# A change to a kernel

A Trainium2 kernel in raw Bass. Each change is traced through the code before it is run; then its result is given, and at the end why.

## The inputs

From the reference program:

~~~python
D_MODEL = 1024
BATCH = 1
SEQ = 1024
DEPTH = 2
GRID_W = 64
CTX_LEN = 256
N_MIXERS = 2
D_RNN = 1024
RG_HEADS = 8
RG_BLOCK = D_RNN // RG_HEADS
RG_CONV = 4
RG_C = 8.0
POOL_WINDOWS = (2, 4, 8, 16)
N_POOL_GROUPS = len(POOL_WINDOWS)
POOL_GROUP = D_MODEL // N_POOL_GROUPS
D_FF = 3 * D_MODEL
FFN_CONV = 3
N_MOD = 6
N_RG_LAYERS = (DEPTH + 1) // 2
N_POOL_LAYERS = DEPTH // 2
EPS = 1e-6
kernel_name = "hybrid_rglru_pool_dit_trunk"
_drawn_inputs = setup_inputs
def setup_inputs(seed: int = 0) -> dict:
    key = jax.random.key(seed)
    ks = iter(jax.random.split(key, 32))
    f32 = jnp.float32
    def nrm(shape, scale):
        return jax.random.normal(next(ks), shape, f32) * scale
    a0 = jax.random.uniform(next(ks), (N_RG_LAYERS, 2, D_RNN), f32, 0.9, 0.999)
    return {
        "x": nrm((BATCH, SEQ, D_MODEL), 1.0),
        "c": nrm((BATCH, D_MODEL), 1.0),
        "ctx": nrm((BATCH, CTX_LEN, D_MODEL), 1.0),
        "c_ctx": nrm((D_MODEL,), 1.0),
        "ada_w": nrm((DEPTH, D_MODEL, N_MOD * D_MODEL), 0.5 * D_MODEL ** -0.5),
        "ada_b": nrm((DEPTH, N_MOD * D_MODEL), 0.01),
        "norm_pre_mix": 1.0 + nrm((DEPTH, D_MODEL), 0.05),
        "norm_post_mix": 1.0 + nrm((DEPTH, D_MODEL), 0.05),
        "norm_pre_ffn": 1.0 + nrm((DEPTH, D_MODEL), 0.05),
        "norm_post_ffn": 1.0 + nrm((DEPTH, D_MODEL), 0.05),
        "rg_w_in": nrm((N_RG_LAYERS, D_MODEL, 2 * D_RNN), D_MODEL ** -0.5),
        "rg_conv_w": nrm((N_RG_LAYERS, RG_CONV, D_RNN), RG_CONV ** -0.5),
        "rg_conv_b": nrm((N_RG_LAYERS, D_RNN), 0.01),
        "rg_gate_a_w": nrm((N_RG_LAYERS, 2, RG_HEADS, RG_BLOCK, RG_BLOCK), RG_BLOCK ** -0.5),
        "rg_gate_a_b": nrm((N_RG_LAYERS, 2, D_RNN), 0.01),
        "rg_gate_x_w": nrm((N_RG_LAYERS, 2, RG_HEADS, RG_BLOCK, RG_BLOCK), RG_BLOCK ** -0.5),
        "rg_gate_x_b": nrm((N_RG_LAYERS, 2, D_RNN), 0.01),
        "rg_lambda": jnp.log(a0) - jnp.log1p(-a0),
        "rg_w_out": nrm((N_RG_LAYERS, D_RNN, D_MODEL), D_RNN ** -0.5),
        "pool_w": nrm((N_POOL_LAYERS, N_POOL_GROUPS, POOL_GROUP, POOL_GROUP), POOL_GROUP ** -0.5),
        "pool_b": nrm((N_POOL_LAYERS, D_MODEL), 0.01),
        "pool_scale": 1.0 + nrm((N_POOL_LAYERS, D_MODEL), 0.1),
        "ffn_w_up": nrm((DEPTH, D_MODEL, 2 * D_FF), D_MODEL ** -0.5),
        "ffn_conv_w": nrm((DEPTH, FFN_CONV, D_FF), FFN_CONV ** -0.5),
        "ffn_conv_b": nrm((DEPTH, D_FF), 0.01),
        "ffn_w_down": nrm((DEPTH, D_FF, D_MODEL), D_FF ** -0.5),
    }
def setup_inputs(seed=0):
    import zlib
    import numpy as np
    out = dict(_drawn_inputs(seed))
    spreads = {}
    factors = {'ctx': 4.244,
     'norm_post_mix': 2.679,
     'norm_post_ffn': 2.917,
     'rg_conv_b': 6.093,
     'rg_gate_a_b': 39.289,
     'rg_gate_x_b': 23.543,
     'pool_b': 8.0,
     'ffn_conv_b': 8.0}
    for name, (base, spread) in spreads.items():
        noise = np.random.default_rng([zlib.crc32(name.encode()), seed]).standard_normal(out[name].shape)
        drawn = base * np.exp(spread * noise) if base else spread * noise
        out[name] = __import__('jax').numpy.asarray(drawn.astype(out[name].dtype))
    for name, factor in factors.items():
        out[name] = (out[name] * factor).astype(out[name].dtype)
    return out
~~~

## The kernel

This version passes the check below. Parts that the changes do not touch are left out, as marked.

~~~python
from contextlib import ExitStack
import concourse.bass as bass
from concourse import mybir
P = 128
D = 1024
T = 1024
NC_ = 256
KT = D // P
HF = 512
NH = 8
FJ = 3 * D // P
GW = 64
# ... lines 13 to 38 left out
def build_trunk(nc, xT, ctxT, params, ada, wA, wB, wC, gatew, poolw, poolcnt, ident_in, outT):
    with ExitStack() as top:
# ... lines 41 to 57 left out
        raw = {"A": rawA, "B": sb("rawB", [P, D]), "C": rawC}
        W_hi = {s: sb(f"W{s}_hi", [P, D], F32R) for s in "ABC"}
        W_lo = {"A": sb("WA_lo", [P, D], F32R), "B": sb("WB_lo", [P, D], F32R), "C": WC_lo}
# ... lines 61 to 90 left out
        X, = overlay(64, ("X", [P, KT, T]))
# ... lines 92 to 128 left out
        def ready_at(name, t, first=False):
            return nth(READY_FIRST if first else READY_ORDER, name, t)
        def unit_at(s, L, j=0):
            return N_STD + (2 * L + j if s == "A" else L)
        def raw_at(s, L, j=0):
# ... lines 134 to 161 left out
        t_raw, t_hi, t_lo, t4_lo = sem("t_raw"), sem("t_hi"), sem("t_lo"), sem("t4_lo")
# ... lines 163 to 192 left out
        scan_ctx, scan_done, ysum_made, gy_made = sem("scan_ctx"), sem("scan_done"), sem("ysum_made"), sem("gy_made")
        u_evac, tap_done, conv_a, conv_done = sem("u_evac"), sem("tap_done"), sem("conv_a"), sem("conv_done")
        gelu_done, f_mul, f_hi, f_ready = sem("gelu_done"), sem("f_mul"), sem("f_hi"), sem("f_ready")
        d_done, d_added, d_copied = sem("d_done"), sem("d_added"), sem("d_copied")
        tile_affine, band_step, band_ready = sem("tile_affine"), sem("band_step"), sem("band_ready")
        cols_full, cols_made = sem("cnt_cols_full"), sem("cnt_cols_made")
        cols_step, cols_ready = sem("cnt_cols_step"), sem("cnt_cols_ready")
        z_done, zt_hi, zt_lo = sem("z_done"), sem("zt_hi"), sem("zt_lo")
        cdiag_step, pool_evac, pool_biased = sem("cnt_diag_made"), sem("pool_evac"), sem("pool_biased")
        last_mul, last_hi, last_ready = sem("last_f_mul"), sem("last_f_hi"), sem("last_f_ready")
        cnt_full = [sem(f"cnt_full{g}") for g in range(4)]
        poolw_full, pool_mm, out_done = sem("poolw_full"), sem("pool_mm"), sem("out_done")
        block = top.enter_context(nc.Block())
        def col(name, n=0, w=1):
            c = _COLS[name] + n
            return par[:, bass.ds(c, w)]
        def flat(banks):
            return banks.rearrange("p a b -> p (a b)")
        def hs(h):
            return slice(h * HF, h * HF + HF)
        H_BASE = {0: 0, 1: 16, 2: 32, 4: 48}
        GATED = [(h, k) for h in range(2) for k in range(KT - 1)] + [(0, KT - 1), (1, KT - 1)]
        LO_POOL = [(0, 0), (0, 1), (1, 0), (1, 1), (1, 2)]
        LO_DVE = [(0, k) for k in range(2, KT)] + [(1, k) for k in range(3, KT)]
        def gated_at(h, k):
            return H_BASE[1] + GATED.index((h, k)) + 1
        FILL = {0: 0, 1: 2, 3: 4}
        AFFINE_BASE = {0: 0, 1: 8, 3: 16}
        BOX_TILES = (6, 7, 4, 5, 2, 3, 0, 1) + tuple(range(KT))
        def cnt_diag(n):
            b = n % 6
            return (W_hi["C"][:], spare[:, 0:D], spare[:, D:2 * D])[b // 2][:, b % 2 * HF:b % 2 * HF + HF]
        def form(q, h):
            if (q, h) == (4, 0):
# ... lines 227 to 240 stand in the diff
        def odds_to(q, h):
            return adds_to(q, h, 0, 2)
        def both_to(q, h):
            return trees_to(q, h)
        def trees_to(q, h):
            return sum(form(n, h) == "tree" for n in range(q))
        def square_slot(q, h, p):
            if q in (1, 2):
                return (sq1, sq2)[q - 1][:, p], 0
            if q in (4, 6) and h == 0:
                return (sq4[:, p % 4] if q == 4 else sq6[:, p]), 0
            if q % 2 == 0 and q:
                return (acc + tuple(S))[p % 4], p // 4 * HF
            return acc[p] if p < 2 else S[p % 2], h * HF
        def square_cols(q, h, p):
            src, at = square_slot(q, h, p)
            return src[:, at:at + HF]
        def ssq_bank(q, h):
            return 2 if q in (3, 7) else 6 + h if q == 4 else 4 + h
        def rb_bank(q, h):
            return 3 if q in (3, 7) and h == 0 else 6 + h
        def wait_h(eng, fill, h, k):
            eng.wait_ge(h_ready[k % 2], 8 * (fill // 2) + 4 * h + k // 2 + 1)
        def wait_new(eng, i, h, m):
            eng.wait_ge(x_new[m % 2], 8 * i + 4 * h + m // 2 + 1)
        @block.sync
        def _(sp_):
            def load_raw(s, n):
                if not (isinstance(n, int) and n == 0):
                    sp_.wait_ge(w_ready[s], n)
                if s != "C" and isinstance(n, int) and n >= NH + REPEATED:
                    n -= REPEATED
                sp_.dma_start(raw[s][:], {"A": wA, "B": wB, "C": wC}[s][n]).then_inc(raw_full[s], 16)
# ... lines 274 to 331 left out
            for n in range(NH + 2, N_STD + 1):
                load_raw("A", n)
                load_raw("B", n)
                if n == NH + 4:
                    sp_.wait_ge(gy_made, NH)
                    for i in range(4):
                        load_x(i, X, res_full)
# ... lines 339 to 344 left out
            def save_x(i, h):
                for q in range(4):
                    wait_new(sp_, i, h, 2 * q)
                    wait_new(sp_, i, h, 2 * q + 1)
                    sp_.dma_start(outT[:, 2 * q:2 * q + 2, hs(h)], X[:, 2 * q:2 * q + 2, hs(h)])\
                       .then_inc(x_saved[q // 2], 16)
            def reload_x(L):
# ... lines 352 to 354 left out
                for h in range(2):
                    for q in range(4):
                        sp_.dma_start(X[:, 2 * q:2 * q + 2, hs(h)], outT[:, 2 * q:2 * q + 2, hs(h)])\
# ... lines 358 to 420 left out
            for h in range(2):
                for m in range(KT):
                    wait_new(sp_, 3, h, m)
                    sp_.dma_start(outT[:, m, hs(h)], X[:, m, hs(h)]).then_inc(out_done, 16)
            sp_.wait_ge(out_done, 16 * 2 * KT)
        @block.tensor
        def _(pe):
# ... lines 428 to 471 left out
            def square_sums(q, h):
                last, total = square_slot(q, h, KT - 1), square_slot(q, h, 0)
                kind = form(q, h)
                if kind == "chain":
                    end = chain_end(q, h)
                    if q % 2 == 0:
                        for p in range(end, KT):
                            pe.wait_ge(sq_made[h], 8 * q + p + 1)
                            column_sums(q, h, *square_slot(q, h, p), p == end, False)
                    pe.wait_ge(sum_even[h], evens_to(q + 1, h))
                    column_sums(q, h, *total, q == 1 or end == KT, q != 1 or end == KT)
                    if q == 1 and end < KT:
                        pe.wait_ge(sq_made[h], 8 * q + KT)
                        column_sums(q, h, *last, False, True)
                elif kind == "late":
                    for n in range(4):
                        if n < 2:
                            pe.wait_ge((sum_even, sum_odd)[n][h], (evens_to, odds_to)[n](q + 1, h))
                        else:
                            pe.wait_ge(sq_made[h], 8 * q + n + 5)
                        column_sums(q, h, *square_slot(q, h, n if n < 2 else n + 4), n == 0, n == 3)
                elif kind == "tree":
                    pe.wait_ge(sum_last[h], trees_to(q + 1, h))
                    column_sums(q, h, *total, True, True)
                else:
                    pe.wait_ge(acc_copied, 1)
                    column_sums(q, h, *total, True, True)
# ... lines 499 to 510 left out
            def norm(q, h):
                square_sums(q, h)
# ... lines 513 to 600 left out
            for m in range(KT):
# ... lines 602 to 604 left out
                for k in range(KT):
# ... lines 606 to 610 left out
                    if (m, k) == (1, 3):
                        square_sums(1, 0)
                    if (m, k) == (1, 7):
                        spread(1, 0)
                    if (m, k) == (5, 5):
                        square_sums(2, 0)
# ... lines 617 to 645 left out
            def down_last(L):
# ... lines 647 to 665 left out
                for n in range(6, 2 * KT):
# ... lines 667 to 673 left out
                    if n == 9:
                        square_sums(q, 0)
                    if n == 11:
                        spread(q, 0)
                square_sums(q, 1)
# ... lines 679 to 708 left out
                else:
                    pe.wait_ge(d_added, d_count(L, 8 * (c - 1)))
                if L == 0 and not first:
                    pe.wait_ge(ada_added, NH + j)
                    ada_columns(4 * NH + 2 * j - 2, 2, ps[:, 0, 0:2])
                quarter("S4", t, first)
                quarter("S1", t, first)
                pe.wait_ge(t1_made, t)
                quarter("S2", t, first)
                pe.wait_ge(up_added, added_at("u0", t))
                quarter("S3", t, first)
                pe.wait_ge(up_added, added_at("u2", t))
                quarter("22", t, first)
                if not last:
                    down(L, j - 1)
            def first_pair(L, h):
                a, b, c = ("A", AB01), ("B", AB45), ("C", AB23)
                joint = 6 if h else 0 if L == 0 else KT
                order = [(u, k) for k in range(joint) for u in (a, b)]
                order += [(u, k) for u in (a, b) for k in range(joint, KT)]
                order += [(c, k) for k in range(KT)]
                for (s, banks), k in order:
                    if k == 0 and s == "C":
                        pe.wait_ge(extra_ready, L + 2)
                        if L == 0:
                            pe.wait_ge(y_evac, 2 * KT)
                    elif k == 0:
                        pe.wait_ge(w_ready[s], unit_at(s, L) + 1)
                    wait_h(pe, 2 + 2 * L, h, k)
                    if (L, h, s) == (0, 0, "A"):
                        if k == 0:
                            pe.wait_ge(y_evac, KT + 5)
                        if k == 3:
# ... lines 742 to 748 stand in the diff
                        mm.then_inc(extra_done if s == "C" else unit_done[s], 1)
            def ffn(L):
                first_pair(L, 0)
                if L == 0:
                    pe.wait_ge(cols_full, 16)
                    pe.matmul(ps[:, 6, 8:8 + 4 * KT], cnt_row[0:4 * KT], ident[0:4 * KT, 0:4 * KT],
                              start=True, stop=True).then_inc(cols_made, 1)
                    ada_columns(4 * NH + 2, 2, ps[:, 6, 0:2])
                norm(2 + 4 * L, 1)
                first_pair(L, 1)
                pe.wait_ge(w_ready["A"], unit_at("A", L, 1) + 1)
                if L == 0:
                    pe.wait_ge(ada_added, NH + 2)
                for k in range(KT):
                    mm = product("A", k * P, [piece(AB67, H_hi, H_lo, k, h) for h in range(2)], k == 0, k == KT - 1)
                mm.then_inc(unit_done["A"], 1)
                if L == 0:
                    pe.wait_ge(u_evac, 2)
                    ada_direct(ps[:, 3, 0:2])
                down(L, 0)
                ffn_step(L, 2)
                with pe.Fori(3, FJ - 1) as j:
                    ffn_step(L, j)
                ffn_step(L, FJ - 1)
                down_last(L)
            ffn(0)
            add_squares(4, 0, range(2, KT))
            norm(4, 0)
            def z_tile(i, hook=False):
                b = 2 * (i % 3)
                if i == 0:
                    pe.wait_ge(poolw_full, 16)
                if i >= 3:
                    pe.wait_ge(zt_lo, i - 2)
# ... lines 783 to 800 left out
                if n >= 4:
                    pe.wait_ge(pool_evac, n - 3)
                if n % 2 == 0:
                    pe.wait_ge(cdiag_step, n // 2 + 1)
                own = range(4 * h, 4 * h + 4)
                def less_count(z, i, **flags):
                    c = (i - 4 * h) * P
                    return pe.matmul(out[:, c:c + P], z[:, i, mt * P:mt * P + P], cnt_diag(n // 2)[:, c:c + P],
                                     **flags)
                for i in own:
                    less_count(ZT_hi, i, start=i == 4 * h, stop=False)
                for i in range(KT):
                    first = 2 * i - w // 2 + 1
                    r0, r1 = max(first, 8 * h), min(first + w + 1, 8 * h + 8)
                    if r0 >= r1:
                        continue
                    at = BAND_AT[g] + (r0 - first) * GW
                    for z in (ZT_hi, ZT_lo):
                        pe.matmul(out[:, (r0 - 8 * h) * GW:(r1 - 8 * h) * GW], z[:, i, mt * P:mt * P + P],
                                  band[:, at:at + (r1 - r0) * GW], start=False, stop=False)
                for i in own:
                    mm = less_count(ZT_lo, i, start=False, stop=i == own[-1])
                mm.then_inc(pool_mm, 1)
            for i in range(3):
                z_tile(i)
            square_sums(4, 1)
            z_tile(3, hook=True)
            for i in range(4, KT):
                z_tile(i)
            for n in range(2 * KT):
                window_sums(n)
                if n == 9:
                    square_sums(5, 0)
                if n == 10:
# ... lines 835 to 841 stand in the diff
            A = act.activation
            def round_hi(s, n):
                act.wait_ge(raw_full[s], 16 * n + 16)
                if not (isinstance(n, int) and n == 0):
                    act.wait_ge(unit_done[s], n)
                A(W_hi[s][:], raw[s][:], ACT.Copy).then_inc(w_hi[s], 1)
            def round_down(L, j):
                n = DN * L + j
                act.wait_ge(raw_full["C"], 16 * n + 16)
                if not (isinstance(n, int) and n == 0):
                    act.wait_ge(d_done, 8 * (FJ * L + j))
                A(W_hi["C"][:], raw["C"][:], ACT.Copy).then_inc(w_hi["C"], 1)
            def round_op(name, L, j):
                t = step_at(L, j)
                dst, _, at = OPS[name]
                if name in ("S1", "S2", "S4"):
                    act.wait_ge(made, made_at(name, t))
                    src, src_at = So_raw, at
                else:
                    s = "A" if name[0] == "1" else "B"
                    src, src_at = raw[s], at
                    act.wait_ge(raw_full[s], 16 * raw_at(s, L, j) + 16)
                    if name == "S3":
                        act.wait_ge(made, made_at("S3", t))
                    if isinstance(j, int) and j == 2:
                        act.wait_ge(unit_done[s], unit_at(s, L, 1) + 1)
                    else:
                        act.wait_ge(op_done, done_at(name, t - 1))
                A(dst[:, at:at + HF], src[:, src_at:src_at + HF], ACT.Copy).then_inc(op_hi, 1)
            def square(q, h, p, src, scale=1.0, bias=0.0):
                if q in (1, 2):
                    if h == 1 and p == 0:
                        act.wait_ge(ssq_done[0], q + 1)
                elif q in (4, 6):
# ... lines 876 to 889 left out
            def fill_h(i, L, ffn_part, h, ks=range(KT)):
                for k in ks:
# ... lines 892 to 1010 left out
            def squares_x(q, i, h, ms):
                for m in ms:
                    wait_new(act, i, h, m)
                    square(q, h, m, X[:, m, hs(h)])
            def fill_ffn(L, h, ks=range(KT)):
                act.wait_ge(coef_ready, 2 + 2 * L)
                fill_h(1 + 2 * L, L, 1, h, ks)
            for m in range(KT):
# ... lines 1019 to 1022 left out
                if m == 5:
                    fill_ffn(0, 0, (0, 1))
                if m == 6:
                    fill_ffn(0, 0, (4, 5))
# ... lines 1027 to 1029 left out
                if m == KT - 1:
                    fill_ffn(0, 0, (6, 7))
# ... lines 1032 to 1040 left out
                if m == 5:
                    fill_ffn(0, 0, (2, 3))
# ... lines 1043 to 1046 left out
            fill_ffn(0, 1)
            def round_t(L, n):
                for k in range(KT // 2):
                    act.wait_ge(t_raw, 16 * L + (0, 8, 4, 12)[n] + k + 1)
# ... lines 1051 to 1056 left out
                A(S[0][:], S[0][:], ACT.Gelu_apprx_tanh).then_inc(gelu_done, 1)
            def copy_p1(t):
                act.wait_ge(op_done, done_at("11", t))
                if isinstance(t, int) and t % UP == 1:
                    act.wait_ge(t4_lo, 4 * (t // UP) + 4)
                if not (isinstance(t, int) and t == 1):
                    act.wait_ge(up_added, added_at("u2", t - 1))
                A(t1[:], ps[:, OUT["11"]], ACT.Copy).then_inc(t1_made, 1)
            def copy_u(L, j, banks):
                if j:
                    act.wait_ge(extra_done, L + 1)
                else:
                    act.wait_ge(unit_done["A"], unit_at("A", L) + 1)
                if FJ * L + j:
                    act.wait_ge(conv_done, FJ * L + j)
                A(Ub[:, 1:T + 1], flat(banks), ACT.Copy).then_inc(u_evac, 1)
                act.wait_ge(u_evac, 2 * L + j + 1)
                if j:
                    act.wait_ge(f_mul, DN * L + j)
                tap(L, j)
            def round_f(L, j):
                act.wait_ge(f_mul, DN * L + j + 1)
                A(F_hi[:], S[1][:], ACT.Copy).then_inc(f_hi, 1)
            def ffn_first(L):
                round_second(L)
                copy_u(L, 0, AB01)
                round_t(L, 0)
                gelu(L, 0)
                round_t(L, 2)
                round_f(L, 0)
                round_down(L, 0)
                copy_u(L, 1, AB23)
                round_t(L, 1)
                if L == 0:
# ... lines 1091 to 1102 stand in the diff
                gelu(L, 1)
                copy_down(L, 7)
                act.wait_ge(unit_done["A"], unit_at("A", L, 1) + 1)
                round_t(L, 3)
                for name in ("S3", "22"):
                    round_op(name, L, 2)
            def copy_down(L, m):
                act.wait_ge(d_done, 8 * FJ * L + m + 1)
                A(Y[:, m], flat((AB01, AB45, AB23)[m % 3]), ACT.Copy).then_inc(d_copied, 1)
            def ffn_step(L, j):
                t = step_at(L, j)
                static = isinstance(j, int)
                last = static and j == FJ - 1
                round_f(L, j - 1)
                copy_p1(t)
                round_down(L, j - 1)
                if not last:
                    round_op("11", L, j + 1)
                    round_op("12", L, j + 1)
                    round_op("S1", L, j + 1)
                else:
                    act.wait_ge(last_full, 16 * L + 16)
                    act.wait_ge(op_done, done_at("12", t))
                    A(W_hi["A"][:], raw["B"][:], ACT.Copy).then_inc(lastw_hi, 1)
                act.wait_ge(up_added, added_at("u1", t))
                act.wait_ge(f_mul, DN * L + j)
                tap(L, j)
                if not last:
                    round_op("S2", L, j + 1)
                    round_op("S4", L, j + 1)
                    round_op("S3", L, j + 1)
                    round_op("22", L, j + 1)
                gelu(L, j)
                if not last:
# ... lines 1137 to 1162 left out
            def z_hi(i):
                act.wait_ge(z_done, i + 1)
                A(ZT_hi[:, i], flat((AB01, AB23, AB45)[i % 3]), ACT.Copy).then_inc(zt_hi, 1)
            squares_x(4, 1, 0, (0, 1))
            norm_root(3, 1)
            squares_x(4, 1, 0, range(2, KT))
            act.wait_ge(acc_done, KT)
            A(square_cols(4, 0, 0), ps[:, 5], ACT.Copy).then_inc(acc_copied, 1)
            norm_root(4, 0)
            act.wait_ge(coef_ready, 4)
            squares_x(4, 1, 1, (0, 1))
            affine(0)
            squares_x(4, 1, 1, (2, 3))
            z_hi(0)
            squares_x(4, 1, 1, range(4, KT))
            z_hi(1)
            z_hi(2)
            norm_root(4, 1)
            affine(1)
            for i in range(3, KT):
                z_hi(i)
            act.wait_ge(d_done, 8 * FJ)
            for s in "AB":
                act.wait_ge(raw_full[s], 16 * raw_at(s, 1) + 16)
                A(W_hi[s][:], raw[s][:], ACT.Copy).then_inc(w_hi[s], 1)
            for n in range(2 * KT):
                h, mt = n // KT, BOX_TILES[n]
                act.wait_ge(pool_evac, n + 1)
                square(5, h, n % KT, Y[:, mt, hs(h)], col("pool_scale", mt), pbs[:, mt:mt + 1])
                A(Y[:, mt, hs(h)], Y[:, mt, hs(h)], ACT.Identity, scale=col("pool_scale", mt),
                  bias=pbs[:, mt:mt + 1]).then_inc(pool_biased, 1)
                if n == 9:
                    norm_root(5, 0)
                if n in (12, 13):
# ... lines 1197 to 1204 stand in the diff
            ffn(1)
        @block.gpsimd
        def _(pool):
            TT = pool.tensor_tensor
            def lo_of_unit(s, n):
                pool.wait_ge(w_hi[s], n + 1)
                TT(W_lo[s][:], raw[s][:], W_hi[s][:].bitcast(F32), ALU.subtract).then_inc(w_ready[s], 1)
            def lo_of_extra(L):
                pool.wait_ge(extra_hi, L + 2)
                TT(W_lo["C"][:], raw["C"][:], W_hi["C"][:].bitcast(F32), ALU.subtract).then_inc(extra_ready, 1)
            def lo_of_odd(i, h, ks=range(1, KT, 2)):
                for k in ks:
                    pool.wait_ge(h_hi, H_BASE[FILL[i]] + 8 * h + k + 1)
                    TT(H_lo[:, k, hs(h)], Y[:, k, hs(h)], H_hi[:, k, hs(h)].bitcast(F32), ALU.subtract)\
                        .then_inc(h_ready[1], 1)
            def odd_sum(q, h, p):
                pool.wait_ge(sq_made[h], 8 * q + p + 1)
                if p > 3:
                    pool.wait_ge(sum_odd[h], odds_to(q, h) + p // 2 - 1)
                to = square_cols(q, h, 1)
                TT(to, to, square_cols(q, h, p), ALU.add).then_inc(sum_odd[h], 1)
            def odd_sums(q, h):
                for p in (3, 5):
                    odd_sum(q, h, p)
            def ada_product(e):
                if isinstance(e, int) and e == 1:
                    pool.wait_ge(e1_full, 16)
                    dst = E_first
                else:
                    pool.wait_ge(e_full, 16 if isinstance(e, int) and e == 0 else 16 * (e - 1))
                    dst = E
                TT(dst[:], dst[:], silu_c[:, :, 0:1].to_broadcast([P, KT, P]), ALU.mult).then_inc(e_mul, 1)
            def add_odd(i, h, ms):
                for m in ms:
# ... lines 1239 to 1243 left out
                    TT(X[:, m, hs(h)], X[:, m, hs(h)], Y[:, m, hs(h)], ALU.add).then_inc(x_new[1], 1)
# ... lines 1245 to 1259 left out
            def fill_ffn(L, h):
                if h == 1 - L:
                    pool.wait_ge(ssq_done[1], 2)
                    pool.memset(Ub[:, 0:1], 0.0)
                    pool.memset(Ub[:, T + 1:T + 2], 0.0)
                lo_of_odd(1 + 2 * L, h)
# ... lines 1266 to 1328 left out
            fill_ffn(0, 1)
# ... lines 1330 to 1434 left out
            fill_ffn(1, 0)
            add_odd(2, 1, (1, 3, 5, 7))
            fill_ffn(1, 1)
            ffn(1)
        @block.vector
        def _(dve):
            TT, STT, TS = dve.tensor_tensor, dve.scalar_tensor_tensor, dve.tensor_scalar
            def even_sum(q, h, p):
                dve.wait_ge(sq_made[h], 8 * q + p + 1)
                if p > 2:
                    dve.wait_ge(sum_even[h], evens_to(q, h) + p // 2 - 1)
                to = square_cols(q, h, 0)
                TT(to, to, square_cols(q, h, p), ALU.add).then_inc(sum_even[h], 1)
            def merge_sums(q, h):
                total, odd = square_cols(q, h, 0), square_cols(q, h, 1)
                dve.wait_ge(sum_even[h], evens_to(q, h) + 3)
                dve.wait_ge(sum_odd[h], odds_to(q, h) + 2)
                TT(total, total, odd, ALU.add).then_inc(sum_both[h], 1)
            def last_sum(q, h):
                total = square_cols(q, h, 0)
                dve.wait_ge(sum_both[h], both_to(q, h) + 1)
                dve.wait_ge(sq_made[h], 8 * q + 8)
                TT(total, total, square_cols(q, h, KT - 1), ALU.add).then_inc(sum_last[h], 1)
            def chain_sums(q, h, ps_):
                for p in ps_:
                    dve.wait_ge(sq_made[h], 8 * q + p + 1)
                    if p > 1:
                        dve.wait_ge(sum_even[h], evens_to(q, h) + p - 1)
                    to = square_cols(q, h, 0)
                    TT(to, to, square_cols(q, h, p), ALU.add).then_inc(sum_even[h], 1)
            def even_sums(q, h):
                for p in range(2, KT, 2):
                    even_sum(q, h, p)
                merge_sums(q, h)
                last_sum(q, h)
# ... lines 1470 to 1475 left out
            def ada_sum(p, i):
# ... lines 1477 to 1480 left out
                dve.tensor_reduce(red[:, i], src[:].rearrange("p k m -> p m k"), mybir.AxisListType.X, ALU.add)\
# ... lines 1482 to 1510 left out
            def scale_tiles(i, q, h, src, fill=True, ks=range(KT)):
                dve.wait_ge(rb_done[h], q + 1)
                for k in ks:
                    STT(Y[:, k, hs(h)], src[:, k, hs(h)], cA[:, i, k:k + 1], ps[:, rb_bank(q, h)],
                        ALU.mult, ALU.mult).then_inc(x_scaled, 1)
                    if fill and k % 2:
                        e = k - 1
                        c = {0: 0, 1: 24, 3: 72}[i] + e
                        dve.wait_ge(h_hi, H_BASE[FILL[i]] + 8 * h + e + 1)
                        STT(H_lo[:, e, hs(h)], Y[:, e, hs(h)], M[:, c:c + 1], H_hi[:, e, hs(h)].bitcast(F32),
                            ALU.add, ALU.subtract).then_inc(h_ready[0], 1)
            def gate_tiles(i, q, h, ms):
                dve.wait_ge(rb_done[h], q + 1)
                for m in ms:
                    STT(Y[:, m, hs(h)], Y[:, m, hs(h)], cG[:, i, m:m + 1], ps[:, rb_bank(q, h)],
                        ALU.mult, ALU.mult).then_inc(y_scaled, 1)
                    if m % 2:
# ... lines 1528 to 1532 left out
                        TT(X[:, m - 1, hs(h)], X[:, m - 1, hs(h)], Y[:, m - 1, hs(h)], ALU.add)\
# ... lines 1534 to 1596 left out
            scale_tiles(0, 0, 0, Y)
            scale_tiles(0, 0, 1, Y)
# ... lines 1599 to 1661 left out
            chain_sums(1, 0, range(1, KT))
# ... lines 1663 to 1669 left out
            chain_sums(2, 0, range(1, KT))
            chain_sums(1, 1, range(1, 4))
            norm_scale(2, 0)
            chain_sums(1, 1, (4,))
            scale_tiles(1, 2, 0, X, ks=range(6))
            chain_sums(1, 1, (5, 6))
            scale_tiles(1, 2, 0, X, ks=(6, 7))
# ... lines 1677 to 1682 left out
            chain_sums(2, 1, range(1, chain_end(2, 1)))
            norm_scale(2, 1)
            scale_tiles(1, 2, 1, X)
# ... lines 1686 to 1703 left out
            def add_down_last(L):
                i, q = 1 + 2 * L, 3 + 4 * L
                for n in range(2 * KT):
# ... lines 1707 to 1714 left out
                    if n in (3, 5, 7):
                        even_sum(q, 0, n - 1)
                    if n == 7:
                        merge_sums(q, 0)
                    if n == 8:
                        last_sum(q, 0)
                    if n in (11, 13):
                        even_sum(q, 1, n - 9)
# ... lines 1723 to 1729 left out
                    norm_scale(4, 0)
            def right_raws(L):
                i, a, half = 1 + 2 * L, 48 * L + 24, KT // 2
                dve.wait_ge(x_scaled, 16 * i + 16)
                dve.wait_ge(affine_made, AFFINE_BASE[i] + 8)
                def minus(out, x, y):
                    return TT(out, x, y, ALU.subtract)
                for k in range(half):
                    minus(T_raw[0][k], Y[:, k, hs(1)], Y[:, k, hs(0)]).then_inc(t_raw, 1)
                dve.wait_ge(x_saved[1], 64 * (L + 1))
                for k in range(half):
                    if k == 2:
                        taps(L, 0)
                    if k % 2:
                        minus(T_raw[2][k], Y[:, k + half, hs(1)], Y[:, k, hs(1)]).then_inc(t_raw, 1)
                    else:
                        STT(T_raw[2][k], Y[:, k + half, hs(1)], dM[:, k:k + 1], Y[:, k, hs(1)],
                            ALU.add, ALU.subtract).then_inc(t_raw, 1)
                gated(L, 0)
                dve.wait_ge(x_saved[0], 64 * (L + 1))
                for k in range(half):
                    dve.wait_ge(t_raw, 16 * L + half + k + 1)
                    if k % 2:
                        TT(T_raw[1][k], T_raw[2][k], Y[:, k, hs(0)], ALU.add).then_inc(t_raw, 1)
                    else:
                        STT(T_raw[1][k], Y[:, k, hs(0)], M[:, a + k:a + k + 1], T_raw[2][k],
                            ALU.add, ALU.add).then_inc(t_raw, 1)
                for k in range(half):
                    dve.wait_ge(t_raw, 16 * L + 2 * half + k + 1)
                    if k % 2:
                        minus(T_raw[3][k], T_raw[1][k], Y[:, k + half, hs(0)]).then_inc(t_raw, 1)
                    else:
                        c = a + k + half
# ... lines 1763 to 1770 stand in the diff
            def conv_left(L, j):
                c = FJ * L + j
                dve.wait_ge(tap_done, c + 1)
                STT(S[0][:], Ub[:, 0:T], col("ffn_conv_w", 72 * L + j), S[0][:], ALU.mult, ALU.add)\
                    .then_inc(conv_a, 1)
            def conv_right(L, j):
                c = FJ * L + j
                dve.wait_ge(conv_a, c + 1)
                STT(S[0][:], Ub[:, 2:T + 2], col("ffn_conv_w", 72 * L + 48 + j), S[0][:], ALU.mult, ALU.add)\
                    .then_inc(conv_done, 1)
            def taps(L, j):
                conv_left(L, j)
                conv_right(L, j)
            def gated(L, j):
                dve.wait_ge(gelu_done, FJ * L + j + 1)
                if isinstance(j, int) and j < 2:
                    if j:
                        dve.wait_ge(unit_done["A"], unit_at("A", L, 1) + 1)
                        dve.wait_ge(d_done, 8 * (FJ * L + j))
                    else:
                        dve.wait_ge(unit_done["B"], unit_at("B", L) + 1)
                    TT(S[1][:], S[0][:], flat(AB67 if j else AB45), ALU.mult).then_inc(f_mul, 1)
                else:
                    dve.wait_ge(d_done, 8 * (FJ * L + j))
                    dve.wait_ge(up_added, added_at("v0", step_at(L, j)))
                    TT(S[1][:], S[0][:], V[:], ALU.mult).then_inc(f_mul, 1)
            def ffn_first(L):
                if L == 0:
                    dve.wait_ge(cols_made, 1)
                    dve.wait_ge(ada_out, NH + 2)
                    dve.reciprocal(cc[:, 1], ps[:, 6, 8:8 + 4 * KT]).then_inc(cols_step, 1)
                    add_ada_bias(ps[:, 6, 0:2], 48, 2, NH + 2)
                right_raws(L)
                if L == 0:
# ... lines 1805 to 1811 stand in the diff
                static = isinstance(j, int)
                first, last = static and j == 2, static and j == FJ - 1
                p = {name: ps[:, OUT[name]] for name in OPS}
                u_0, u_1 = Ub[:, 1:HF + 1], Ub[:, HF + 1:T + 1]
                if not first:
# ... lines 1817 to 1823 stand in the diff
                if L == 0:
                    if not first:
                        add_ada_bias(ps[:, 0, 0:2], 46 + 2 * j, 2, NH + 1 + j)
                    ada_sum(j, 0)
                dve.wait_ge(op_done, done_at("S2", t))
                TT(U2[:], t1[:], p["S2"], ALU.add).then_inc(up_added, 1)
                dve.wait_ge(up_added, added_at("u2", t))
                dve.wait_ge(op_done, done_at("S1", t))
                TT(u_1, U2[:], p["S1"], ALU.add).then_inc(up_added, 1)
                dve.wait_ge(up_added, added_at("u1_part", t))
                dve.wait_ge(op_done, done_at("S4", t))
                TT(u_1, u_1, p["S4"], ALU.add).then_inc(up_added, 1)
                dve.wait_ge(op_done, done_at("S3", t))
                TT(U2[:], U2[:], p["S3"], ALU.add).then_inc(up_added, 1)
                dve.wait_ge(up_added, added_at("u3", t))
                TT(V[:, hs(1)], U2[:], p["S1"], ALU.add).then_inc(up_added, 1)
                conv_left(L, j)
                dve.wait_ge(op_done, done_at("22", t))
                TT(V[:, hs(0)], U2[:], p["22"], ALU.subtract).then_inc(up_added, 1)
                if not last:
                    add_down(L, j - 1)
                    return
                conv_right(L, j)
                dve.wait_ge(gelu_done, FJ * (L + 1))
                dve.wait_ge(up_added, added_at("v0", t))
                dve.wait_ge(f_ready, DN * (L + 1))
                for h in range(2):
                    TT(S[1][:, hs(h)], S[0][:, hs(h)], V[:, hs(h)], ALU.mult).then_inc(last_mul, 1)
                for h in range(2):
                    dve.wait_ge(last_hi, 2 * L + h + 1)
                    TT(W_lo["B"][:, hs(h)], S[1][:, hs(h)], W_hi["B"][:, hs(h)].bitcast(F32),
                       ALU.subtract).then_inc(last_ready, 1)
            def ffn(L):
                ffn_first(L)
# ... lines 1858 to 1863 left out
            def z_lo(i):
                dve.wait_ge(zt_hi, i + 1)
                TT(ZT_lo[:, i], flat((AB01, AB23, AB45)[i % 3]), ZT_hi[:, i].bitcast(F32), ALU.subtract)\
                    .then_inc(zt_lo, 1)
            scale_tiles(2, 4, 0, X, False)
            gate_tiles(1, 3, 1, (6, 7))
            chain_sums(4, 1, range(1, chain_end(4, 1)))
            for i in range(3):
                z_lo(i)
            norm_scale(4, 1)
            scale_tiles(2, 4, 1, X, False)
            for i in range(3, KT):
                z_lo(i)
            for n in range(2 * KT):
                h, mt = n // KT, BOX_TILES[n]
                if n < KT and n % 2 == 0:
                    dve.wait_ge(cnt_full[mt // 2], 16)
                dve.wait_ge(pool_mm, n + 1)
                TT(Y[:, mt, hs(h)], ps[:, n % 4], cnt[mt // 2][:, hs(h)], ALU.mult).then_inc(pool_evac, 1)
                if n in (4, 6, 8):
                    even_sum(5, 0, n - 2)
                if n == 8:
                    merge_sums(5, 0)
                    last_sum(5, 0)
                if n == 10:
                    norm_scale(5, 0)
                if n in (11, 13):
                    even_sum(5, 1, n - 9)
                if n == 11:
                    dve.wait_ge(pool_biased, KT)
                    gate_tiles(2, 5, 0, (0, 1))
                if n == 12:
                    gate_tiles(2, 5, 0, range(2, 6))
                if n == 13:
# ... lines 1898 to 1911 stand in the diff
            norm_scale(6, 1)
            scale_tiles(3, 6, 1, X)
            ffn(1)
            gate_tiles(3, 7, 1, range(KT))
def kernel(**inputs):
    import numpy as np
    import concourse.bacc as bacc
    from concourse.bass_utils import run_bass_kernel_spmd as run
    a = {k: np.asarray(v) for k, v in inputs.items()}
    def channel_major(x):
        return np.ascontiguousarray(x.reshape(x.shape[0], -1, P).transpose(2, 1, 0))
    def columns(v):
        return v.reshape(-1, P).T
    def out_tiles(w):
        return w.reshape(KT, P, -1, P).transpose(2, 1, 0, 3).reshape(-1, P, D)
    par = np.concatenate([columns(a[n]) for n in (
        "ada_b", "norm_pre_mix", "norm_post_mix", "norm_pre_ffn", "norm_post_ffn", "rg_conv_w", "rg_conv_b",
        "rg_gate_a_b", "rg_gate_x_b", "rg_lambda", "pool_b", "pool_scale", "ffn_conv_w", "ffn_conv_b")]
        + [np.stack([columns(a["c"]), columns(a["c_ctx"])], axis=-1).reshape(P, 16)], axis=1)
    w_in, w_out = out_tiles(a["rg_w_in"][0]), out_tiles(a["rg_w_out"][0])
    up = [out_tiles(a["ffn_w_up"][i]) for i in range(2)]
    down = a["ffn_w_down"].reshape(2 * FJ, P, D)
    pool = a["pool_w"][0].reshape(2, 2, 2, P, 256).transpose(0, 3, 1, 2, 4).reshape(2, P, D)
    slot_a = np.concatenate([w_in[NH:], w_out[0::2], up[0][:FJ], up[1][:FJ]])
    slot_b = np.concatenate([w_in[:NH], w_out[1::2], up[0][FJ:], up[1][FJ:]])
    gw = np.stack([a["rg_gate_a_w"][0], a["rg_gate_x_w"][0]], axis=1)
    gw = gw.transpose(2, 3, 0, 1, 4).reshape(NH, P, 4, P)
    ada = np.concatenate([out_tiles(a["ada_w"][i]) for i in range(2)])
    def reach(n, w):
        t = np.arange(n)
        return np.clip(t + w // 2, 0, n) - np.clip(t - w // 2, 0, n)
    cnt = np.stack([(1.0 / np.outer(reach(GR, w), reach(GW, w))).reshape(T) for w in WINDOWS]).astype(np.float32)
    arrays = {
        "xT": channel_major(a["x"][0]), "ctxT": channel_major(a["ctx"][0]), "params": par, "ada": ada,
# ... lines 1946 to 1955 left out
~~~

## The check

Each version is built for the chip and then run in the instruction-level simulator with its race detector on. The run must end, and the outputs must be finite and agree with the reference within bounds. A version can fail by a data race, a semaphore race, a deadlock, NaN or inf, wrong values, a read of memory that it has not written, or a refusal by the build. The simulator fills memory that was never written with NaN and refuses most reads of bytes that still belong to an earlier tile. The race detector takes semaphore waits and drains, with what follows from them, as order. Queue order serves between TensorE's matmuls and transposes, except in the row-tile case below; on another engine it does not order a compute instruction's write after an earlier compute instruction's read, whatever the distance. It also counts as data races, when nothing orders them, two engines on one PSUM bank and 32-partition quadrant, reads included; two matmuls from different row tiles of one tiling mode into one bank and quadrant; and two Pool instructions in which different Q7 cores both read or both write the same 16 partitions, the cores being counted from each operand's start partition. A wait on an engine's compute instruction covers its earlier compute instructions. Most reads of SBUF or PSUM bytes last written under another tensor's name are refused, padding included.

## Change 1, to the kernel above

~~~diff
--- before.py
+++ after.py
@@ -227,14 +227,16 @@
                 return "acc"
             if q == 1 or q and q % 2 == 0:
                 return "chain"
-            return "late" if q in (3, 7) and h else "tree"
+            return "late" if q and h else "tree"
         def adds_to(q, h, chain, pairs, tree=0):
             each = {"chain": chain, "tree": pairs + tree, "late": pairs, "acc": 0}
             return sum(each[form(n, h)] for n in range(q))
         def chain_end(q, h):
             if (q, h) == (1, 1):
                 return KT - 1
-            return KT - 2 if h and q % 2 == 0 or q == 6 else KT
+            if (q, h) == (6, 0):
+                return KT - 3
+            return KT - 2 if h and q % 2 == 0 else KT
         def evens_to(q, h):
             each = {"tree": 3, "late": 2, "acc": 0}
             return sum(chain_end(n, h) - 1 if form(n, h) == "chain" else each[form(n, h)] for n in range(q))
@@ -742,7 +744,9 @@
                             square_sums(1, 1)
                         if k == 7:
                             spread(1, 1)
-                    if (L, h, s, k) == (1, 0, "A", 2):
+                    if (L, h, s, k) == (1, 0, "A", 1):
+                        square_sums(5, 1)
+                    if (L, h, s, k) == (1, 0, "A", 4):
                         spread(5, 1)
                     mm = product(s, k * P, [piece(banks, H_hi, H_lo, k, h)], k == 0, k == KT - 1)
                     if h == 1 and k == KT - 1:
@@ -835,7 +839,6 @@
                     spread(5, 0)
             square_sums(6, 0)
             spread(6, 0)
-            square_sums(5, 1)
             ffn(1)
         @block.scalar
         def _(act):
@@ -1091,12 +1094,14 @@
                     act.wait_ge(ada_out, NH + 3)
                 for name in ("S4", "S1"):
                     round_op(name, L, 2)
-                act.wait_ge(t_raw, 16 * (L + 1))
+                act.wait_ge(t_raw, 16 * L + 12)
                 copy_down(L, 0)
                 copy_down(L, 1)
                 for name in ("11", "12"):
                     round_op(name, L, 2)
                 for m in range(2, 6):
+                    if m == 4:
+                        act.wait_ge(t_raw, 16 * (L + 1))
                     copy_down(L, m)
                 round_op("S2", L, 2)
                 copy_down(L, 6)
@@ -1197,8 +1202,9 @@
                     squares_x(6, 2, 0, ((0, 1), range(2, KT))[n - 12])
             norm_root(6, 0)
             round_extra(1)
+            fill_ffn(1, 0, (0, 1))
             norm_root(5, 1)
-            fill_ffn(1, 0)
+            fill_ffn(1, 0, range(2, KT))
             squares_x(6, 2, 1, range(KT))
             norm_root(6, 1)
             fill_ffn(1, 1)
@@ -1763,8 +1769,8 @@
                         STT(T_raw[3][k], T_raw[1][k], M[:, c:c + 1], Y[:, k + half, hs(0)],
                             ALU.subtract, ALU.subtract).then_inc(t_raw, 1)
                 dve.wait_ge(t_raw, 16 * L + 4 * half)
-            def right_lo(L, n):
-                for k in range(KT // 2):
+            def right_lo(L, n, ks=range(KT // 2)):
+                for k in ks:
                     dve.wait_ge(t_hi, 16 * L + (0, 8, 4, 12)[n] + k + 1)
                     TT(T_lo[n][:, k], T_raw[n][k], T_hi[n][:, k].bitcast(F32), ALU.subtract)\
                         .then_inc(t_lo, 1)
@@ -1805,7 +1811,9 @@
                     add_ada_bias(ps[:, 3, 0:2], 50, 2, NH + 3)
                 right_lo(L, 0)
                 taps(L, 1)
-                right_lo(L, 1)
+                right_lo(L, 1, (0, 1))
+                gated(L, 1)
+                right_lo(L, 1, (2, 3))
                 right_lo(L, 2)
             def ffn_step(L, j):
                 t = step_at(L, j)
@@ -1817,7 +1825,8 @@
                     conv_right(L, j - 1)
                 if L == 0 and not first:
                     ada_sum(j - 1, 1)
-                gated(L, j - 1)
+                if not first:
+                    gated(L, j - 1)
                 dve.wait_ge(op_done, done_at("12", t))
                 dve.wait_ge(t1_made, t)
                 TT(u_0, t1[:], p["12"], ALU.add).then_inc(up_added, 1)
@@ -1898,14 +1907,11 @@
                     gate_tiles(2, 5, 0, (6, 7))
                 if n == 14:
                     chain_sums(6, 0, (1, 2))
-            chain_sums(6, 0, (3, 4, 5))
+            chain_sums(6, 0, (3, 4))
             norm_scale(6, 0)
-            even_sum(5, 1, 6)
-            merge_sums(5, 1)
-            last_sum(5, 1)
-            scale_tiles(3, 6, 0, X, ks=range(2))
+            scale_tiles(3, 6, 0, X, ks=range(6))
             norm_scale(5, 1)
-            scale_tiles(3, 6, 0, X, ks=range(2, KT))
+            scale_tiles(3, 6, 0, X, ks=(6, 7))
             dve.wait_ge(pool_biased, 2 * KT)
             gate_tiles(2, 5, 1, range(KT))
             chain_sums(6, 1, range(1, chain_end(6, 1)))
~~~

### Trace

1. Hunks in order.
- `form`: every odd q with h=1 becomes "late", so only (5,1) changes. `chain_end(6,0)` goes 6 → 5.
- `first_pair`: `square_sums(5,1)` enters at A, k=1 (bank 5), `spread(5,1)` moves k=2 → 4 (bank 7), and the old `square_sums(5,1)` goes.
- Act `ffn_first`: the `t_raw` wait becomes 16L+12, with the full one at m=4 (guards Y).
- Act tail: `fill_ffn(1,0,(0,1))` runs before `norm_root(5,1)`, the rest after.
- DVE: `right_lo` takes `ks`; `gated(L,1)` moves into `ffn_first` and leaves the first `ffn_step`.
- DVE tail: `chain_sums(6,0,(3,4))`; even_sum(5,1,6), merge and last go; scale tiles split 0..5 and 6,7.

2. Form table for h=1. (0,1): `q and h` is 0, so "tree" stays. (3,1) and (7,1) were late. (5,1): tree → late. Its even count goes 3 → 2. DVE issues `even_sum(5, 1, n - 9)` at n=11, 13, so p=2, 4: two increments. `evens_to(6,1)` thus equals what is issued, and chain (6,1) starts from that base. `odd_sums` issues p=3, 5: two, matching `pairs`. `trees_to(q,1)` beyond q=5 falls to 1, and the removed merge and last took their increments along. Does another wait expect them? The printed ones all use `trees_to`; lines 876 to 889 are left out.

3. Value of (5,1). The late branch sums slot 0 (0+2+4), slot 1 (1+3+5), then `n + 4` = 6 and 7 after `sq_made[1]` ≥ 47 and 48. All eight tiles appear once, with start at n=0 and stop at n=3. Slots are acc[0], acc[1], S[0], S[1], columns 512 to 1023; square 6 replaces the tile that even_sum 4 consumed, as in the tree form.

4. Who overwrites those slots next? Square (6,1,p) writes `(acc + tuple(S))[p % 4]` at `p // 4 * HF`, so p=4..7 hit exactly them. Act issues these after `norm_root(5,1)`, which must consume bank 5, the result of the PE reads. The fills of k=0, 1 that now come earlier write H and Y half 0. The acc and S tiles live beside H. The reuse is ordered.

5. Chain (6,0). end=5: PE takes p=5, 6, 7 with start at p=5, then waits for `sum_even[0]` ≥ `evens_to(7,0)`, whose share for q=6 is now 4. DVE does (1,2) at n=14 and (3,4): four increments. The slots are `sq6[:, p]`, distinct for each p, so tile 5 remains intact. The sum is 0..4 in the total plus 5, 6, 7. PE already read tiles 6 and 7 at this place. Counts agree.

6. Could the new place of `square_sums(5,1)` close a cycle? PE at A k=0 needs `h_ready[0]`; DVE gives it inside scale tile k=1, after `h_hi` ≥ 48+0+1 = 49. Act fills k=0, 1 before `norm_root(5,1)`, so 49 and 50 arrive. At k=1 PE needs `h_ready[1]`, from Pool's `lo_of_odd` k=1 at `h_hi` ≥ 50. Then PE reads the squares; its inputs are DVE n=13, Pool's odd sums and Act's squares, all earlier. DVE meanwhile waits at k=3 for `h_hi` ≥ 51, Act's fill of k=2, which follows `norm_root(5,1)`, which follows PE at k=1. That chain is open. Without the early fill it would have closed on itself.

7. `spread(5,1)` at k=4 needs DVE `norm_scale(5,1)`, which follows scale tiles 0..5. Tile 5 waits for `h_hi` ≥ 53, Act's fill k=4; Act is then past its root and needs no further PE result for these fills that the printed lines show. Tiles 6, 7 follow, and `gate_tiles(2,5,1)` waits `rb_done[1]` ≥ 6. Pool's body before `fill_ffn(1,0)` is left out, but the printed calls put `add_odd(2,1)` after it, so the later spread does not hold the fill back there. No cycle.

8. Banks. The Trainium skill's PSUM page says collisions and zero regions go by bank × quadrant. (5,1) sums use bank 5; the interleaved products with h=0 use halves of AB01 and AB45, banks 0 and 4. Bank 5 is next written by sums (6,1), in `norm(6,1)`, after `spread(5,1)`, which descends from Act's read. (6,0) used bank 4, whose root was read before H could be filled. Bank 7 carries the spread; AB67 products come later. The start flag in bank 5 clears nothing of bank 0 or 4.

9. Act's weaker wait. `t_raw` per L: 1..4 read Y tiles 0..3 both halves; 5..8 read Y 4..7 half 1 and Y 0..3 half 1; 9..12 read Y 0..3 half 0; 13..16 read Y 4..7 half 0. `copy_down` 0..3 overwrite Y 0..3 after 12 and `copy_down` 4 onward after 16. For L=1 the values are 28 and 32. Increments come from DVE alone, in order. The round_op calls between read raw or So_raw and carry their own waits. Each overwritten tile has lost its readers by then.

10. `gated(L,1)` moved. It waits gelu 2, `unit_done["A"]`, and `d_done` ≥ 8 (L=0). Act's `gelu(L,1)` lies after `copy_down` 6, so DVE blocks with `right_lo(1,(2,3))` and `right_lo(2)` pending. Does anything before the gelu need those? Act's copies need `d_done`, from PE `down(L,0)`; down needs F, W C and bank copies. Down m=7 reuses AB45 after copy m=4, issued before the gelu. `t_raw` 16 is complete, since `right_raws` precedes; `taps(L,1)` precedes too. T_lo is for the quarter products of `ffn_step(L,2)`, behind down. Pool's part is left out; nothing printed ties it to T_lo[1].

11. Data of the moved multiply. S[1] is overwritten after `d_done` ≥ 8, so F 0 was rounded by Act, subtracted by Pool and consumed by PE. AB67 is finished by the unit wait, while Act reads AB01, AB45, AB23. `f_mul` reaches 2 sooner; `round_f(L,1)` and `tap(L,2)` want just that. The first step skips the multiply under `if not first`, so it happens once. u_0 still follows the gelu wait in DVE's own program. `t_lo` keeps its order: n=0, n=1 k=0..3, n=2.

12. Weighing. No certain fault came up. The riskiest new piece is the circle PE k=1 → Act root → DVE tile 3, opened by `fill_ffn(1, 0, (0, 1))` before `norm_root(5, 1)`; next is Y reuse at 16L+12, closed by the m == 4 wait. The remaining doubt sits in left-out Pool lines and the waits of `square`. The forecast is that the version passes.

Verdict before the run: it passes the check (chance of passing: 88 in 100).

### Result

The version passed the check. It also gave the right result on a Trainium2 chip.

## Why change 1 passed

A near version deadlocked:

~~~text
DeadlockException: Deadlock detected!
simulate(): machine quiescent with 31 timeline(s) still parked — deadlock:
  core 0 I-3016: parked on SemWait { wait: SyncWait { sync_type: semaphore, id: 193, ant_name: Some("h_ready_even"), wait_mode: sem_ge_imm, wait_value: Some(17), wait_reg: None }, receive_overhead_ns: 29 }
  core 0 I-323: parked on SemWait { wait: SyncWait { sync_type: semaphore, id: 203, ant_name: Some("x_new_even"), wait_mode: sem_ge_imm, wait_value: Some(21), wait_reg: None }, receive_overhead_ns: 0 }
[cut]
~~~

From that version to this one:

~~~diff
--- before.py
+++ after.py
@@ -1203,6 +1203,7 @@
             norm_root(6, 0)
             round_extra(1)
+            fill_ffn(1, 0, (0, 1))
             norm_root(5, 1)
-            fill_ffn(1, 0)
+            fill_ffn(1, 0, range(2, KT))
             squares_x(6, 2, 1, range(KT))
             norm_root(6, 1)
~~~

The fragile place is the PE, Act and DVE circle in layer 1. `square_sums(5, 1)` now sits inside `first_pair(1, 0)` at `(1, 0, "A", 1)`, behind the `wait_h` for k=0. That wait needs `h_ready[0]` ≥ 8·2+0+0+1 = 17. DVE gives the 17th increment in `scale_tiles(3, 6, 0, X, ks=range(6))` at k=1, after `h_hi` ≥ 48+0+0+1 = 49. Act supplies this only through `fill_ffn(1, 0, (0, 1))`, now placed before `norm_root(5, 1)`.

In the near version all of `fill_ffn(1, 0)` followed `norm_root(5, 1)`. The root depends on PE's sums for (5,1), PE was stopped before them, and DVE was stopped at 49. The message shows `h_ready_even` with wait value 17, PE's k=0 wait. The `x_new_even` wait of 21 is 8·2+4·1+0+1, tile 0 of i=2, h=1, which `gate_tiles(2, 5, 1, range(KT))` makes later on DVE. Its waiter is likely the save on the sync queue. Act's own parked line is cut.

With the early fill, `h_hi` reaches 50, both `h_ready` semaphores reach 17, PE passes k=0 and k=1, and the sums run. The rule comes from the code's waits: each engine's program must issue what the others wait for before its own dependent wait.

The trace in hindsight. The forecast was right. Step 6 decided it: it found the circle, its 49, 50 and 51 recount, and it foresaw that without the early fill the circle would close, as the near version's run shows. The near version stops already at k=0, before the sums at k=1.

Step 1 is false in "every odd q with h=1 becomes "late"": `form(1, 1)` returns "chain" first, so only q=3, 5 and 7 are late. Its conclusion that only (5,1) changes is true.

Step 2 left open the waits in the omitted part of `square`, and steps 7 and 10 rested on omitted Pool lines; the pass settles these for the checker. The omitted body of `norm_root` is also assumed in steps 4 and 6.

To carry over. When a reduction on PE is moved behind a wait for freshly filled tiles, check that the engine doing the fill issues the tiles for that wait before its own wait on the reduction, and follow the path through any third engine with real semaphore values.
